# A change to a kernel

A Trainium2 kernel in Tile for eight cores. Each change is traced through the code before it is run; then its result is given, and at the end why.

## The inputs

From the reference program:

~~~python
D_MODEL = 2048
BATCH = 1
SEQ = 256
DEPTH = 1
POOL_WINDOWS = (2, 4, 8, 16)
POOL_GROUPS = 4
POOL_GROUP_DIM = D_MODEL // 16
POOL_WIDTH = POOL_GROUPS * POOL_GROUP_DIM
SB_HEAD_DIM = 128
SB_HEADS = D_MODEL // 256
SB_WIDTH = SB_HEADS * SB_HEAD_DIM
SB_BLOCK = 128
GLA_HEADS = 4
GLA_DK = D_MODEL // 16
GLA_DV = D_MODEL // 16
GLA_KEY_WIDTH = GLA_HEADS * GLA_DK
GLA_WIDTH = GLA_HEADS * GLA_DV
GLA_RANK = 16
GLA_TAU = 16.0
GLA_CHUNK = 64
N_BRANCH = 3
D_FF = ((8 * D_MODEL // 3 + 255) // 256) * 256
RMS_EPS = 1e-6
IN_WIDTHS = (POOL_WIDTH, SB_WIDTH, SB_WIDTH, SB_WIDTH,
             GLA_KEY_WIDTH, GLA_KEY_WIDTH, GLA_WIDTH, GLA_WIDTH, GLA_RANK,
             N_BRANCH * D_MODEL)
IN_COLS = POOL_WIDTH + 3 * SB_WIDTH + 2 * GLA_KEY_WIDTH + 2 * GLA_WIDTH + GLA_RANK + N_BRANCH * D_MODEL
kernel_name = "hybrid_pool_stickbreak_gla_gated"
_first_inputs = setup_float32
_narrow_inputs = setup_float32
~~~

The reference program's inputs, by name, type and shape, before any split over the cores:

~~~text
x: bfloat16 [1, 256, 2048]
c: bfloat16 [1, 2048]
w_ada: bfloat16 [1, 2048, 12288]
b_ada: bfloat16 [1, 12288]
g_norm1: bfloat16 [1, 2048]
w_in: bfloat16 [1, 2048, 11792]
w_pool: bfloat16 [1, 4, 128, 128]
pool_scale: bfloat16 [1, 4, 128]
sb_q_gain: bfloat16 [1, 128]
sb_k_gain: bfloat16 [1, 128]
gla_w_a2: bfloat16 [1, 16, 512]
gla_b_a2: bfloat16 [1, 512]
gla_out_gain: bfloat16 [1, 128]
w_br_pool: bfloat16 [1, 512, 2048]
w_br_sb: bfloat16 [1, 1024, 2048]
w_br_gla: bfloat16 [1, 512, 2048]
w_out: bfloat16 [1, 2048, 2048]
g_norm2: bfloat16 [1, 2048]
w_ff_gate: bfloat16 [1, 2048, 5632]
w_ff_up: bfloat16 [1, 2048, 5632]
w_ff_down: bfloat16 [1, 5632, 2048]
~~~

## The kernel

This version passes the check below. Parts that the changes do not touch are left out, as marked.

~~~python
import numpy as np
import ml_dtypes
from concourse import mybir, bass
import concourse.replica_groups as rg
BF = mybir.dt.bfloat16
F32 = mybir.dt.float32
U8 = mybir.dt.uint8
AF = mybir.ActivationFunctionType
OP = mybir.AluOpType
P = 128
D = 2048
KT = 16
FF = 704
EPS = 1e-6
LEVELS = (64, 32, 16, 8, 4, 2, 1)
RSP = float(P ** -0.5)
def input_shard_spec():
    return {}
def _consts():
    j = np.arange(P)[:, None]
    i = np.arange(P)[None, :]
    lower = (j > i).astype(np.uint8)
# ... lines 23 to 31 left out
    for g, w in enumerate((2, 4, 8, 16)):
        t = np.arange(256)[None, :]
        s = np.arange(256)[:, None]
        m = ((s <= t) & (s > t - w)) / np.minimum(t + 1, w) - (s == t)
        pool[g, :, :256] = m[:128]
# ... lines 37 to 41 left out
def kernel(tc, ins, outs):
# ... lines 43 to 46 left out
    pool_d = nc.inline_tensor(pool_np, name="pool_tab")
    par_d = nc.inline_tensor(par_np, name="par_tab")
    eye_d = nc.inline_tensor(np.eye(P, dtype=np.uint8), name="eye_tab")
    pid = nc.sync.partition_id()
    par = pid % 2
    pg = pid // 2
    vpid = nc.vector.partition_id()
    tpid = nc.tensor.partition_id()
    vpar, tpar = vpid % 2, tpid % 2
    hb, vhb, thb = (pid // 2) % 2, (vpid // 2) % 2, (tpid // 2) % 2
    w_in = ins["w_in"][0]
    w_ada = ins["w_ada"][0]
    x = ins["x"][0]
    last = []
    def after(a, b):
        tc.add_manual_dep(a.ins, b.ins.name,
                          mybir.DependencyInfo(mybir.DependencyClass.Sync, mybir.DependencyReason.DATA), reason="order")
    def wload(dst, src, depth=3, gate=None):
        i_ = nc.sync.dma_start(out=dst, in_=src)
        if gate is not None:
            after(i_, gate)
        elif len(last) >= depth:
            after(i_, last[-depth])
        last.append(i_)
        return i_
    def kload(dst, src, parts=2, gate=None):
        v = src.rearrange("(k p) c -> p k c", p=P)
        n = dst.shape[1] // parts
        for h in range(parts):
            wload(dst[:, h * n:(h + 1) * n, :], v[:, h * n:(h + 1) * n, :], gate=gate if h == 0 else None)
    with tc.sbuf_pool(name="w", bufs=1) as wp, tc.sbuf_pool(name="s", bufs=1) as sp, \
            tc.psum_pool(name="ps", bufs=8) as pp:
        def ps(name, shape=None, dt=F32):
            return pp.tile(shape or [P, 512], dt, name=name, tag="p", bufs=8)
        def w8(name, n=256):
            return wp.tile([P, KT, n], BF, name=name, tag="w8", bufs=6)
        stg = sp.tile([P, P], BF, name="stg")
        nc.vector.memset(stg[:], 0.0)
        eye8 = sp.tile([P, P], U8, name="eye8")
        spid = nc.scalar.partition_id()
        spar = spid % 2
        shb = (spid // 2) % 2
        nc.scalar.dma_start(out=eye8[:], in_=eye_d[:, :])
        nc.scalar.dma_start(out=stg[0:16, :], in_=ins["c"][0].rearrange("(k i) -> k i", i=P))
        wa_own = sp.tile([P, 2, 16], BF, name="wa_own")
        nc.scalar.dma_start(out=stg[32:33, :], in_=ins["sb_q_gain"][:, :])
        nc.scalar.dma_start(out=stg[33:34, :], in_=ins["sb_k_gain"][:, :])
        dmy = sp.tile([P, 1], F32, name="dmy")
        dmo = sp.tile([P, 1], F32, name="dmo")
        nc.vector.memset(dmy[:], 0.0)
        def preload(f):
            nc.scalar.activation(dmo[:], dmy[:], f)
        preload(AF.Tanh)
        gpid = nc.gpsimd.partition_id()
        gpar = gpid % 2
        nc.gpsimd.dma_start(out=stg[35:36, :], in_=ins["gla_out_gain"][:, :])
        nc.gpsimd.dma_start(out=stg[34:35, :], in_=ins["pool_scale"][0, bass.ds(gpid // 2, 1), :])
        nc.gpsimd.dma_start(out=wa_own[:], in_=w_in[bass.ds(gpid * 256, 256), 5632:5648].rearrange("(c p) a -> p c a", p=P))
        xt = []
        for t in range(2):
            xt_ = sp.tile([P, D], BF, name=f"x{t}", tag=f"e{t}")
            wload(xt_[:], x[t * P:(t + 1) * P, :])
            xt.append(xt_)
        bada = ins["b_ada"][0].rearrange("(j r c i) -> j r c i", j=6, r=8, c=2)
        nc.sync.dma_start(out=stg[16:28, :], in_=bada[:, bass.ds(pid, 1)].rearrange("j r c i -> j (r c) i"))
        nc.sync.dma_start(out=stg[28:30, :], in_=ins["g_norm1"][0, bass.ds(pid * 256, 256)].rearrange("(c i) -> c i", i=P))
        nc.sync.dma_start(out=stg[30:32, :], in_=ins["g_norm2"][0, bass.ds(pid * 256, 256)].rearrange("(c i) -> c i", i=P))
        wada = {}
        def load_ada(j):
            wada[j] = w8(f"wada{j}")
            kload(wada[j][:], w_ada[:, bass.ds(pid * 256 + j * D, 256)])
        load_ada(1)
        wada[0] = w8("wada0")
        wada0_src = w_ada[:, bass.ds(pid * 256, 256)].rearrange("(k p) c -> p k c", p=P)
        wload(wada[0][:, 0:12], wada0_src[:, 0:12])
        wload(wada[0][:, 12:16], wada0_src[:, 12:16])
        mod = sp.tile([P, 12], F32, name="mod")
        m1f = sp.tile([P, 20], F32, name="m1")
        m1 = m1f[:].bitcast(BF)
        m1rf = sp.tile([P, 8, 20], F32, name="m1r")
        m1r = m1rf[:].bitcast(BF)
        g4 = sp.tile([P, 4, 256], BF, name="g4")
        sg = sp.tile([P, 256], BF, name="sg")
        qk = sp.tile([P, 2, 256], F32, name="qk")
        snd = sp.tile([P, 256], F32, name="snd", tag="k1", bufs=2)
        vn = sp.tile([P, 2, 256], BF, name="vn")
        snv = sp.tile([P, 256], BF, name="snv")
        ys = [sp.tile([P, 256], BF, name=f"ys{i}") for i in range(2)]
        yr = [sp.tile([P, 8, 256], BF, name=f"yr{i}") for i in range(2)]
        ms = [sp.tile([P, 2, P], BF, name=f"ms{t}") for t in range(2)]
        mr = [sp.tile([P, 8, 2, P], BF, name=f"mr{t}") for t in range(2)]
        XW = (129, 130)
        xsf = [sp.tile([P, XW[t]], F32, name=f"xs{t}") for t in range(2)]
        xs = [b[:].bitcast(BF) for b in xsf]
        xrf = [sp.tile([P, 8, XW[t]], F32, name=f"xr{t}") for t in range(2)]
        xr = [b[:].bitcast(BF) for b in xrf]
        os_ = [sp.tile([P, 256], BF, name=f"os{t}") for t in range(2)]
        or_ = [mr[t][:].rearrange("p r c f -> p r (c f)") for t in range(2)]
        fr = [yr[t][:].rearrange("p r f -> p (r f)").rearrange("p (c r f) -> p c r f", c=2, r=8) for t in range(2)]
        wblk = {}
        def load_blk(name, off, width=P):
            if width == 256:
                wblk[name] = w8(name)
                kload(wblk[name][:], w_in[:, bass.ds(off, width)])
            else:
                wblk[name] = wp.tile([P, KT, width], BF, name=f"w_{name}", tag="w4", bufs=6)
                kload(wblk[name][:], w_in[:, bass.ds(off, width)])
        wA = w8("wA", 272)
        wA_src = w_in[:, bass.ds(pid // 4 * 256 + (1 - hb * par) * (hb * 1024 + par * 512 + 3584), 256)].rearrange("(k p) c -> p k c", p=P)
        wload(wA[:, 0:12, 0:256], wA_src[:, 0:12])
        cst8 = sp.tile([P, 17 * P], U8, name="cst8")
        pmat = sp.tile([P, 384], BF, name="pmat")
        parc = sp.tile([P, 2], F32, name="parc")
        wa2 = sp.tile([16, P], BF, name="wa2")
        ba2 = sp.tile([1, P], BF, name="ba2")
        wpool = sp.tile([P, P], BF, name="wpool")
        nc.sync.dma_start(out=wa2[:], in_=ins["gla_w_a2"][0][:, bass.ds(pg * 128, 128)])
        nc.sync.dma_start(out=ba2[:], in_=ins["gla_b_a2"][:, bass.ds(pg * 128, 128)])
        nc.sync.dma_start(out=parc[:], in_=par_d[bass.ds(pid, 1)].rearrange("g s t -> (g s) t"))
        wload(wA[:, 12:16, 0:256], wA_src[:, 12:16])
        gA = len(last) - 1
        wload(cst8[:], cst_d[:, :])
        load_blk("X", pg * 256 + par * 1024 + 512, 256)
        nc.sync.dma_start(out=wpool[:], in_=ins["w_pool"][0][bass.ds(pg, 1)].rearrange("g c d -> (g c) d"))
        nc.sync.dma_start(out=pmat[:], in_=pool_d[bass.ds(pg, 1)].rearrange("g s t -> (g s) t"))
        load_blk("C", pg * 128 + par * (pg * 128 - 2560) + 5120, 256)
        xo = sp.tile([P, 2, 256], BF, name="xo")
        for j in range(2):
            load_blk(f"G{j}", pid * 256 + (5648 + j * D), 256)
        ident = sp.tile([P, P], F32, name="ident")
        identb = sp.tile([P, P], BF, name="identb")
        nc.vector.tensor_copy(out=identb[:], in_=eye8[:])
        nc.vector.tensor_copy(out=ident[:], in_=eye8[:])
        ones = sp.tile([P, P], BF, name="ones")
        nc.vector.memset(ones[:], 1.0)
        mhalf = sp.tile([P, 2], F32, name="mhalf")
        nc.vector.memset(mhalf[:], -0.5)
        col = sp.tile([P, 40], F32, name="col")
        th = sp.tile([P, KT], F32, name="th")
        hc = sp.tile([P, KT], F32, name="hc")
        cT = sp.tile([P, KT], BF, name="cT")
        qgs = sp.tile([P, 1], F32, name="qgs")
        BAD, G1, G2, QG, KG, PSC, OG = 16, 28, 30, 32, 33, 34, 35
        def small():
            pst = ps("pst", [P, P], BF)
            nc.tensor.transpose(pst[:], stg[:], identb[:])
            nc.vector.tensor_copy(out=col[:], in_=pst[:, 0:40])
            nc.scalar.activation(th[:], col[:, 0:16], AF.Tanh, scale=0.5)
            nc.vector.tensor_scalar(out=hc[:], in0=col[:, 0:16], scalar1=0.5, scalar2=None, op0=OP.mult)
            nc.vector.scalar_tensor_tensor(out=cT[:], in0=th[:], scalar=1.0, in1=hc[:], op0=OP.add, op1=OP.mult)
            nc.vector.tensor_scalar(out=qgs[:], in0=col[:, QG:QG + 1], scalar1=RSP, scalar2=None, op0=OP.mult)
        def rsqrt_mean(buf):
            nc.gpsimd.tensor_tensor(out=buf, in0=buf, in1=mhalf[:, 0:buf.shape[-1]], op=OP.pow)
        def ada(j, dst=None):
            pm = [ps(f"pm{c}") for c in range(2)]
            for k in range(KT):
                for c in range(2):
                    nc.tensor.matmul(pm[c][:, 0:1], wada[j][:, k, c * P:(c + 1) * P], cT[:, k:k + 1],
                                     start=(k == 0), stop=(k == KT - 1))
            dst = mod[:, 2 * j:2 * j + 2] if dst is None else dst
            for c in range(2):
                i = BAD + 2 * j + c
                w_ = nc.vector.tensor_tensor(out=dst[:, c:c + 1], in0=pm[c][:, 0:1], in1=col[:, i:i + 1], op=OP.add)
            return w_
        shared = [m1rf[:], g4[:, 1:4], qk[:, 1], vn[:, 1]] + [b[:] for b in yr + mr + xrf]
        with tc.collective(replica_groups=[list(range(8))], shared_outs=shared, sems=17) as cc:
            sems = list(cc.sems)
            def bcast(dst, src, repeat=None, rearrange=None):
                s = sems.pop()
                inc = cc.remote_dma_broadcast_einops(dst, src, remote_sem=s, repeat=repeat, rearrange=rearrange)
                cc.wait_inc(s, inc, acquire=[dst])
            blks = [nc.cur_bb.bb]
            def swap(dst, *sends):
                s = sems.pop()
                for arm in tc.SwitchCoreId([mybir.EngineType.Pool], n=128):
                    for xor, to, src in sends:
                        peer = rg.get_cc_xor_peer_info(arm.logical, xor)
                        cc.remote_dma(to, src, remote_sem=s, pid=peer.peer_pid, routing_id=peer.peer_routing_id, dma_engine_mask=peer.peer_dma_mask)
                blks.append(nc.cur_bb.bb)
                cc.wait_inc(s, 16 * len(sends), acquire=[dst])
            ss = sp.tile([P, 2, 2], F32, name="ss")
            xns = [sp.tile([P, D], BF, name=f"xn{t}", tag=f"e{2 + t}") for t in range(2)]
            rs1 = sp.tile([P, 2], F32, name="rs1")
            xnT = sp.tile([P, KT, 256], BF, name="xnT")
            for t in range(2):
# ... lines 232 to 234 left out
                r_ = rs1[:, t:t + 1]
                nc.gpsimd.tensor_tensor(out=r_, in0=ss[:, t, 0:1], in1=ss[:, t, 1:2], op=OP.add)
                nc.gpsimd.tensor_scalar(out=r_, in0=r_, scalar1=1.0 / D, scalar2=EPS, op0=OP.mult, op1=OP.add)
                rsqrt_mean(r_)
            for t in range(2):
                nc.vector.tensor_scalar(out=xns[t][:], in0=xt[t][:], scalar1=rs1[:, t:t + 1], scalar2=None, op0=OP.mult)
            small()
            for t in range(2):
                nc.gpsimd.tensor_copy(out=xo[:, t, :], in_=xt[t][:, bass.ds(gpid * 256, 256)])
            for t in range(2):
                for q in range(2):
                    pt = ps("ptx", [P, 8, P], BF)
                    for i in range(8):
                        k = q * 8 + i
                        nc.tensor.transpose(pt[:, i, :], xns[t][:, k * P:(k + 1) * P], identb[:])
                    dst = xnT[:, q * 8:q * 8 + 8, t * P:(t + 1) * P]
                    if q == 0:
                        nc.scalar.copy(out=dst, in_=pt[:])
                    else:
                        nc.vector.tensor_copy(out=dst, in_=pt[:])
            ada(1)
            nc.vector.scalar_tensor_tensor(out=m1f[:, 0:2], in0=mod[:, 2:4], scalar=1.0, in1=col[:, G1:G1 + 2], op0=OP.add, op1=OP.mult)
            m1b = nc.vector.tensor_copy(out=m1[:, 8:40], in_=wa_own[:].rearrange("p c a -> p (c a)"))
            a0w = ada(0, m1f[:, 2:4])
            after(last[gA], a0w)
            bcast(m1rf[:], m1f[:], repeat="R p f -> S p R f")
            pwm = ps("pwm")
            for _ in range(7):
                nc.tensor.matmul(pwm[:], identb[:], xnT[:, 0:2, :].rearrange("p k t -> p (k t)"), start=True, stop=True)
            nc.gpsimd.tensor_copy(out=wA[:, :, 256:272].rearrange("p (r c) a -> p r c a", c=2), in_=m1r[:, :, 8:40].rearrange("p r (c a) -> p r c a", c=2))
            hT = sp.tile([P, KT, 256], BF, name="hT")
            who = "DADDADDADDADDADP"
            for k in range(KT):
                r, c = divmod(k, 2)
                sc, sh = m1rf[:, r, c:c + 1], m1rf[:, r, 2 + c:3 + c]
                if who[k] == "A":
                    nc.scalar.activation(hT[:, k, :], xnT[:, k, :], AF.Identity, scale=sc, bias=sh)
                else:
                    e_ = nc.vector if who[k] == "D" else nc.gpsimd
                    e_.tensor_scalar(out=hT[:, k, :], in0=xnT[:, k, :], scalar1=sc, scalar2=sh, op0=OP.mult, op1=OP.add)
            cst = sp.tile([P, 17 * P], BF, name="cst")
            nc.gpsimd.tensor_copy(out=cst[:, 0:9 * P], in_=cst8[:, 0:9 * P])
            preload(AF.Softplus)
            late = sp.tile([P, 2048], F32, name="late", tag="xnT")
            x1n = late[:, 768:1280].rearrange("p (t c) -> p t c", t=2)
            act = [late[:, t * 384:(t + 1) * 384].bitcast(BF).rearrange("p (m t) -> p m t", m=6) for t in range(2)]
            for t in range(2):
                nc.gpsimd.memset(act[t][64:P, 0, :], 0.0)
            v2 = sp.tile([P, 2], F32, name="v2")
            gah = sp.tile([P, 2], F32, name="gah")
            AW = (P, P + 1)
            sx2 = [sp.tile([P, 2, P], BF, name=f"sx2{t}") for t in range(2)]
            fs = [sp.tile([P, 2, 8, P], BF, name=f"fs{t}", tag=f"e{1 + 2 * t}") for t in range(2)]
            def projT(name, c, p_):
                for k in range(KT):
                    nc.tensor.matmul(p_[:, 0:256], wblk[name][:, k, c * P:(c + 1) * P], hT[:, k, :], start=(k == 0), stop=(k == KT - 1))
                    yield
# ... lines 292 to 306 left out
            def fill(n):
                for _ in range(n):
                    if next(queue, 1) == 1:
                        return
            def bc(ap, n):
                return ap.unsqueeze(1).to_broadcast([P, n, P])
            pA = [ps(f"pA{t}") for t in range(2)]
            for k in range(KT):
                for t in range(2):
                    nc.tensor.matmul(pA[t][:, 0:272], hT[:, k, t * P:(t + 1) * P], wA[:, k, :], start=(k == 0), stop=(k == KT - 1))
            lo = sp.tile([P, 2, 16], BF, name="lo")
            for t in range(2):
                nc.vector.tensor_copy(out=lo[:, t, :], in_=pA[t][:, 256:272])
            for t in range(2):
                nc.scalar.copy(out=g4[:, 0, t * P:(t + 1) * P], in_=pA[t][:, bass.ds(shb * P, P)])
            for t in range(2):
                nc.vector.tensor_copy(out=sg[:, t * P:(t + 1) * P], in_=pA[t][:, bass.ds((1 - vhb) * P, P)])
            pX1 = [ps(f"pX1{t}") for t in range(2)]
            fill(6)
            plo = ps("plo", [P, 256], BF)
            lowT = sp.tile([16, 256], BF, name="lowT")
# ... lines 328 to 330 left out
            swap(g4[:, 1:4], (1, g4[:, 1], g4[:, 0]), (2, g4[:, 2], sg[:]), (3, g4[:, 3], sg[:]))
            nc.gpsimd.tensor_copy(out=cst[:, 9 * P:], in_=cst8[:, 9 * P:])
            fill(5)
            pX = ps("pX")
            for t in range(2):
                o = pX[:, t * P:(t + 1) * P]
                nc.tensor.matmul(o, lowT[:, t * P:(t + 1) * P], wa2[:], start=True, stop=False)
                nc.tensor.matmul(o, ones[0:1, :], ba2[:], start=False, stop=True)
            gn = sp.tile([P, 256], BF, name="gn")
            nc.scalar.activation(gn[:], pX[:, 0:256], AF.Softplus, scale=-1.0)
            preload(AF.Exp)
            fill(21)
            for t in range(2):
                w_ = nc.vector.tensor_copy(out=snd[:, t * P:(t + 1) * P], in_=pX1[t][:, bass.ds((1 - vpar) * P, P)])
            for t in range(2):
                nc.scalar.copy(out=qk[:, 0, t * P:(t + 1) * P], in_=pX1[t][:, bass.ds(spar * P, P)])
            ssq = sp.tile([P, 4], F32, name="ssq")
            rqk = sp.tile([P, 4], F32, name="rqk")
            sqj = sp.tile([P, P], BF, name="sqj")
            def sumsq(b):
                for t in range(2):
                    nc.scalar.activation(sqj[:], qk[:, b, t * P:(t + 1) * P], AF.Square, accum_out=ssq[:, 2 * b + t:2 * b + t + 1])
                r_ = ssq[:, 2 * b:2 * b + 2]
                nc.gpsimd.tensor_scalar(out=r_, in0=r_, scalar1=1.0 / P, scalar2=EPS, op0=OP.mult, op1=OP.add)
                rsqrt_mean(r_)
            swap(qk[:, 1], (1, qk[:, 1], snd[:]))
            sumsq(0)
            sbm = sp.tile([P, 384], BF, name="sbm")
# ... lines 359 to 361 left out
            sbn = sp.tile([P, 384], F32, name="sbn")
            nc.gpsimd.tensor_scalar(out=sbn[:], in0=sbm[:], scalar1=-1.0, scalar2=30000.0, op0=OP.add, op1=OP.mult)
            E = sp.tile([P, 2, 8, P], BF, name="E", tag="e0")
            qe = sp.tile([P, 2, 8, P], BF, name="qe", tag="e1")
            ke = sp.tile([P, 2, 8, P], BF, name="ke", tag="e2")
            gt_ = sp.tile([P, D], BF, name="gt", tag="e3")
# ... lines 368 to 381 left out
            qkg = sp.tile([P, 512], BF, name="qkg")
# ... lines 383 to 392 left out
            qks = sp.tile([P, 2, 2, P], F32, name="qks")
# ... lines 394 to 402 left out
            qn = sp.tile([P, 256], F32, name="qn", tag="k2", bufs=2)
            kn = sp.tile([P, 256], F32, name="kn", tag="k2", bufs=2)
# ... lines 405 to 428 left out
            wl = wp.tile([P, KT, 896], BF, name="wl")
# ... lines 430 to 435 left out
            for i in range(6):
                t_ = wp.tile([P, D], BF, name=f"wd{i}", tag="w4", bufs=6)
# ... lines 438 to 443 left out
            thr = sp.tile([P, 256], F32, name="thr", tag="k3")
            nc.scalar.activation(thr[:].rearrange("p (t f) -> p t f", t=2), pC[:, :, 0:P], AF.Tanh, scale=0.5)
            preload(AF.Softplus)
            sr = sp.tile([P, 256], F32, name="sr")
# ... lines 448 to 452 left out
            sm = sp.tile([P, 2, 8, P], BF, name="sm", tag="e0")
# ... lines 454 to 469 left out
            spz = sp.tile([P, 384], F32, name="spz", tag="m15", bufs=2)
            lb = sp.tile([P, 384], F32, name="lb", tag="m15", bufs=2)
            lkm = sp.tile([P, 384], BF, name="lkm")
# ... lines 473 to 482 left out
            aw = sp.tile([P, 384], BF, name="aw")
            nc.scalar.activation(aw[:], lb[:], AF.Exp)
            scores(0)
            def uv(t):
                return g4[:, bass.ds(2 - 2 * thb, 1), t * P:(t + 1) * P].rearrange("p o f -> p (o f)")
# ... lines 488 to 490 left out
            plT = sp.tile([P, 256], BF, name="plT")
            nc.scalar.copy(out=plT[:], in_=pP[:, 0:256])
            sc2 = sp.tile([P, 2], F32, name="sc2")
# ... lines 494 to 498 left out
            sx = sp.tile([P, P], BF, name="sx")
# ... lines 500 to 502 left out
            def vnt(t):
                return vn[:, bass.ds(1 - tpar, 1), t * P:(t + 1) * P].rearrange("p o f -> p (o f)")
            nc.tensor.matmul(pY[:, 0:P], vnt(0), aw[:, 0:P], start=True, stop=True)
            nc.tensor.matmul(pY[:, P:256], vnt(0), aw[:, P:256], start=True, stop=False)
            nc.tensor.matmul(pY[:, P:256], vnt(1), aw[:, 256:384], start=False, stop=True)
            nc.scalar.copy(out=ys[0][:], in_=pY[:, 0:256])
            bcast(yr[0][:], ys[0][:], repeat="R p f -> S p R f")
            pP2 = ps("pP2")
            nc.tensor.matmul(pP2[:, 0:256], wpool[:], plT[:], start=True, stop=True)
            yp = sp.tile([P, 256], F32, name="yp", tag="k3")
            nc.vector.tensor_scalar(out=yp[:], in0=pP2[:, 0:256], scalar1=sc2[:, 0:1], scalar2=None, op0=OP.mult)
            fill(8)
            pO = ps("pO")
            for t in range(2):
                dst = pO[:, t * P:(t + 1) * P]
                for l in range(8):
                    nc.tensor.matmul(dst, sm[:, t, l, :], uv(t), start=(l == 0), stop=(l == 7 and t == 0))
                if t == 1:
                    nc.tensor.matmul(dst, sx[:], uv(0), start=False, stop=True)
            sso = sp.tile([P, 2], F32, name="sso")
            for t in range(2):
                nc.scalar.activation(sqj[:], pO[:, t * P:(t + 1) * P], AF.Square, scale=RSP, accum_out=sso[:, t:t + 1])
            nc.gpsimd.tensor_scalar(out=sso[:], in0=sso[:], scalar1=1.0 / P, scalar2=EPS, op0=OP.mult, op1=OP.add)
            rsqrt_mean(sso[:])
            yn = sp.tile([P, 256], BF, name="yn")
            for t in range(2):
                ts_ = slice(t * P, (t + 1) * P)
                nc.vector.scalar_tensor_tensor(out=yn[:, ts_], in0=pO[:, ts_], scalar=sso[:, t:t + 1], in1=sr[:, ts_], op0=OP.mult, op1=OP.mult)
            fill(20)
            pyT = ps("pyT", [P, 256], BF)
            for t in range(2):
                nc.tensor.transpose(pyT[:, t * P:(t + 1) * P], yn[:, t * P:(t + 1) * P], identb[:])
            w_ = nc.vector.scalar_tensor_tensor(out=ys[1][:], in0=pyT[:], scalar=sc2[:, 1:2], in1=yp[:], op0=OP.mult, op1=OP.add)
            after(last[gates[0]], w_)
            bcast(yr[1][:], ys[1][:], repeat="R p f -> S p R f")
            fill(1000)
            pto = ps("pto", [P, 2, 256], BF)
# ... lines 540 to 542 left out
            xx = sp.tile([P, 4, 256], F32, name="xx", tag="e0")
            xoT, x1T = xx[:, 0:2], xx[:, 2:4]
            nc.vector.tensor_copy(out=xoT, in_=pto[:])
            def br(t):
                tok = slice(t * P, (t + 1) * P)
                for c in range(2):
                    pb = ps("pb")
                    cs = slice(c * P, (c + 1) * P)
                    srcs = ((1, [(r, r, 0) for r in range(8)]), (0, [(12 + g, 2 * g + 1, 1) for g in range(4)]),
                            (2, [(8 + g, 2 * g, 1) for g in range(4)]))
                    for b, lst in srcs:
                        for n, (wk, r, j) in enumerate(lst):
                            nc.tensor.matmul(pb[:, b * P:(b + 1) * P], wbr[:, wk, cs], yr[j][:, r, tok], start=(n == 0), stop=(n == len(lst) - 1))
                    mg = sp.tile([P, 3, P], BF, name="mg", tag="m15", bufs=2)
                    nc.vector.scalar_tensor_tensor(out=mg[:], in0=gt[:, c, :, tok], scalar=1.0, in1=pb[:, 0:384].rearrange("p (b t) -> p b t", b=3),
                                                   op0=OP.add, op1=OP.mult)
                    nc.vector.tensor_tensor(out=mg[:, 0], in0=mg[:, 0], in1=mg[:, 1], op=OP.add)
                    w_ = nc.vector.tensor_tensor(out=ms[t][:, c, :], in0=mg[:, 0], in1=mg[:, 2], op=OP.add)
                after(last[gates[1 + t]], w_)
                bcast(mr[t][:], ms[t][:], repeat="R p c f -> S p R c f")
            def wo(t, c):
                tok = slice(t * P, (t + 1) * P)
                aw_ = AW[t]
                po = ps("po")
                for k in range(KT):
                    r, cc_ = divmod(k, 2)
                    nc.tensor.matmul(po[:, 0:P], wout[:, k, c * P:(c + 1) * P], mr[t][:, r, cc_, :], start=(k == 0), stop=(k == KT - 1))
                nc.vector.scalar_tensor_tensor(out=x1T[:, c, tok], in0=po[:, 0:P], scalar=gah[:, c:c + 1], in1=xoT[:, c, tok], op0=OP.mult, op1=OP.add)
                nc.scalar.activation(sx2[t][:, c], x1T[:, c, tok], AF.Square)
                nc.vector.tensor_scalar(out=xs[t][:, c * aw_:c * aw_ + P], in0=x1T[:, c, tok], scalar1=v2[:, c:c + 1], scalar2=None, op0=OP.mult)
            def wo_send(t):
                aw_ = AW[t]
                pq = ps("pq")
                for c in range(2):
                    nc.tensor.matmul(pq[:, 0:1], sx2[t][:, c, :], ones[:, 0:1], start=(c == 0), stop=(c == 1))
                w_ = nc.vector.tensor_copy(out=xsf[t][:, aw_:aw_ + 1], in_=pq[:, 0:1])
                after(last[gates[3 + t]], w_)
                bcast(xrf[t][:], xsf[t][:], repeat="R p f -> S p R f")
            def warm(n):
                pw = ps("pw")
                for _ in range(n):
                    nc.tensor.matmul(pw[:, 0:256], identb[:], identb[:].unsqueeze(1).to_broadcast([P, 2, P]), start=True, stop=True)
            br(0)
            br(1)
            ada(4)
            nc.vector.scalar_tensor_tensor(out=v2[:], in0=mod[:, 8:10], scalar=1.0, in1=col[:, G2:G2 + 2], op0=OP.add, op1=OP.mult)
            ada(2)
            nc.vector.tensor_scalar(out=gah[:], in0=mod[:, 4:6], scalar1=0.5, scalar2=None, op0=OP.mult)
            warm(5)
            wo(0, 0)
            wo(0, 1)
# ... lines 594 to 604 left out
            def col_src(src):
                cb = sp.tile([P, P], F32, name="cb", bufs=2)
                nc.vector.tensor_copy(out=cb[:], in_=src.to_broadcast([P, P]))
                return cb
            def col_out(dst, cb):
                pc = ps("pc")
                nc.tensor.matmul(pc[:, 0:P], cb[:], ident[:], start=True, stop=True)
                nc.vector.tensor_copy(out=dst, in_=pc[:, 0:P])
            def col_bcast(dst, src):
                col_out(dst, col_src(src))
            shc = sp.tile([P, 2, 6], F32, name="shc")
            rsb = [late[:, 1536 + t * P:1664 + t * P] for t in range(2)]
            def rs2(t):
                s8 = sp.tile([P, 1], F32, name="s8", bufs=2)
                nc.vector.reduce_sum(out=s8[:], in_=xrf[t][:, :, AW[t]:AW[t] + 1].rearrange("p r o -> p (r o)"), axis=mybir.AxisListType.X)
                nc.gpsimd.tensor_scalar(out=s8[:], in0=s8[:], scalar1=1.0 / D, scalar2=EPS, op0=OP.mult, op1=OP.add)
                rsqrt_mean(s8[:])
                return s8
            def ffmm(t, lhs):
                p_ = ps("pf")
                for k in range(KT):
                    r, c = divmod(k, 2)
                    nc.tensor.matmul(p_[:, 0:AW[t]], lhs(k), xr[t][:, r, c * AW[t]:(c + 1) * AW[t]], start=(k == 0), stop=(k == KT - 1))
                return p_
            SLt = sp.tile([P, 2048], F32, name="SLt", tag="hT")
            SL = [SLt[:, t * 768:(t + 1) * 768].rearrange("p (m t) -> p m t", m=6) for t in range(2)]
            def gate_mm(t, j):
                if j < 2:
                    return ffmm(t, lambda k: wg[:, k, j * P:j * P + P])
                return ffmm(t, lambda k: wl[:, k, (j - 2) * P:(j - 1) * P])
            def gate_post(t, j, p_):
                n = 64 if j == 5 else P
                if t == 1 and j > 1:
                    nc.vector.tensor_copy(out=shc[:, 0, j:j + 1], in_=p_[:, P:P + 1])
                tg = sp.tile([P, P], F32, name="tg", bufs=3)
                nc.vector.tensor_tensor(out=tg[0:n], in0=p_[0:n, 0:P], in1=rsb[t][0:n, :], op=OP.mult)
                nc.scalar.activation(SL[t][64:P, j, :], tg[0:64], AF.Silu, bias=shc[0:64, 0, j:j + 1])
                if n == P:
                    nc.scalar.activation(SL[t][0:64, j + 1, :], tg[64:P], AF.Silu, bias=shc[64:P, 0, j:j + 1])
            def up_mm(t, m):
                if m < 4:
                    return ffmm(t, lambda k: wl[:, k, 384 + m * P:512 + m * P])
                return ffmm(t, lambda k: wu[:, k, (m - 4) * P:(m - 3) * P])
            def up_post(t, m, p_):
                a0 = 64 if m == 0 else 0
                if t == 1 and m:
                    nc.vector.tensor_copy(out=shc[:, 1, m:m + 1], in_=p_[:, P:P + 1])
                sh = shc[a0:P, 1, m:m + 1] if m else shc[a0:P, 0, 5:6]
                tu = sp.tile([P, P], F32, name="tu", bufs=5)
                nc.vector.tensor_tensor(out=tu[a0:P], in0=p_[a0:P, 0:P], in1=rsb[t][a0:P, :], op=OP.mult)
                nc.vector.scalar_tensor_tensor(out=act[t][0:P - a0, m, :], in0=tu[a0:P], scalar=sh, in1=SL[t][a0:P, m, :], op0=OP.add, op1=OP.mult)
            def down(t, c, mid=None):
                for q in range(2):
                    last_ = q == 1 and (t, c) == (0, 1)
                    pds = [ps("pd") for _ in range(2 if last_ else 1)]
                    for i in range(4):
                        s = 4 * q + i
                        pd = pds[i // 2 if last_ else 0]
                        for m in range(6):
                            nc.tensor.matmul(pd[:, i * P:(i + 1) * P], wd[m][:, s * 256 + c * P:s * 256 + c * P + P], act[t][:, m, :],
                                             start=(m == 0), stop=(m == 5))
                    if q == 0 and mid:
                        mid()
                    dst = fs[t][:, c, 4 * q:4 * q + 4, :].rearrange("p s t -> p (s t)")
                    if last_:
                        for h in range(2):
                            w_ = nc.scalar.copy(out=dst[:, h * 256:(h + 1) * 256], in_=pds[h][:, h * 256:(h + 1) * 256])
                    elif q:
                        w_ = nc.scalar.copy(out=dst, in_=pd[:])
                    else:
                        nc.vector.tensor_copy(out=dst, in_=pd[:])
                bcast(fr[t][:, c], fs[t][:, c], rearrange="R p S c -> S p R c")
                return w_
            dga = sp.tile([P, 2, P], BF, name="dga")
            fsum = sp.tile([P, 2, P], BF, name="fsum")
            def fin1():
                pf = ps("pfin")
                for c in range(2):
                    nc.tensor.matmul(pf[:, c * P:(c + 1) * P], fsum[:, c, :], dga[:, c, :], start=True, stop=True)
                nc.vector.tensor_tensor(out=os_[1][:], in0=pf[:, 0:256], in1=x1n[:, 1, :], op=OP.add)
                bcast(or_[1], os_[1][:], repeat="R p f -> S p R f")
            def fin0():
                pf = ps("pfin")
                for c in range(2):
                    if c == 1:
                        warm(12)
                    for r in range(8):
                        nc.tensor.matmul(pf[:, c * P:(c + 1) * P], fr[0][:, c, r, :], dga[:, c, :], start=(r == 0), stop=(r == 7))
                    cs = slice(c * P, (c + 1) * P)
                    nc.vector.tensor_tensor(out=os_[0][:, cs], in0=pf[:, cs], in1=x1n[:, 0, cs], op=OP.add)
                for h in range(2):
                    q = slice(h * 64, h * 64 + 64)
                    bcast(or_[0][q], os_[0][q], repeat="R p f -> S p R f")
            def store(t):
                st = []
                for h in range(2 - t):
                    q = slice(h * 64, h * 64 + 64) if t == 0 else slice(0, P)
                    st.append(nc.sync.dma_start(out=out[t * P + q.start:t * P + q.stop, :], in_=or_[t][q].rearrange("p r c -> p (r c)")))
                return st
            p0 = [gate_mm(0, j) for j in range(2)]
# ... lines 705 to 713 left out
            for j in range(2):
                gate_post(1, j, p1[j])
            pg_ = {(t, j): ps("pf") for j in (2, 3, 4) for t in range(2)}
            for q in range(4):
                for j in (2, 3, 4):
# ... lines 719 to 726 left out
            for t in range(2):
                nc.vector.tensor_copy(out=x1n[:, t, :], in_=px1[t][:, 0:256])
            pu = {(t, j): ps("pf") for j in (5, 6) for t in range(2)}
            for q in range(4):
                for j in (5, 6):
# ... lines 732 to 741 left out
            for m in range(2, 6):
                for t in (1, 0):
                    up_post(t, m, up_mm(t, m))
            down(1, 0)
            ada(5)
            for c in range(2):
                nc.vector.tensor_scalar(out=dga[:, c, :], in0=identb[:], scalar1=mod[:, 10 + c:11 + c], scalar2=None, op0=OP.mult)
            down(1, 1)
            down(0, 0)
            for c in range(2):
                with nc.allow_low_precision("sum of eight bf16 partials, rounded once"):
                    nc.vector.reduce_sum(out=fsum[:, c, :], in_=fr[1][:, c].rearrange("p r t -> p t r"), axis=mybir.AxisListType.X)
            lastw = down(0, 1, fin1)
            after(store(1)[0], lastw)
            fin0()
            store(0)
        kinds = {"InstTensorLoad", "InstMemset", "InstMatmult", "InstActivation", "InstTensorTensor", "InstTensorScalarPtr", "InstTensorCopy", "InstTensorReduce",
                 "InstRemoteDMABroadcastHostgenTriggerAnt"}
        for bb in blks:
            prev = {}
            for i_ in list(bb.instructions):
# ... lines 763 to 765 left out
                if e_ in prev:
                    tc.add_manual_dep(i_, prev[e_], mybir.DependencyInfo(mybir.DependencyClass.NoSync, mybir.DependencyReason.DATA), reason="order")
                prev[e_] = i_.name
~~~

## The check

Each version is built for the chip and then run in the instruction-level simulator with its race detector on. The run must end, and the outputs must be finite and agree with the reference within bounds. A version can fail by a data race, a semaphore race, a deadlock, NaN or inf, wrong values, a read of memory that it has not written, or a refusal by the build. The simulator fills memory that was never written with NaN and refuses most reads of bytes that still belong to an earlier tile. Tile gives a tile its slot at its first write; tiles of one tag take their slots in the order in which the code first writes them, while other ready work may be reordered; a deadlock over slots is found when the kernel is built.

## Change 1, to the kernel above

~~~diff
--- before.py
+++ after.py
@@ -50,10 +50,7 @@
     pid = nc.sync.partition_id()
     par = pid % 2
     pg = pid // 2
-    vpid = nc.vector.partition_id()
-    tpid = nc.tensor.partition_id()
-    vpar, tpar = vpid % 2, tpid % 2
-    hb, vhb, thb = (pid // 2) % 2, (vpid // 2) % 2, (tpid // 2) % 2
+    hb = (pid // 2) % 2
     w_in = ins["w_in"][0]
     w_ada = ins["w_ada"][0]
     x = ins["x"][0]
@@ -80,25 +77,30 @@
             return pp.tile(shape or [P, 512], dt, name=name, tag="p", bufs=8)
         def w8(name, n=256):
             return wp.tile([P, KT, n], BF, name=name, tag="w8", bufs=6)
-        stg = sp.tile([P, P], BF, name="stg")
-        nc.vector.memset(stg[:], 0.0)
-        eye8 = sp.tile([P, P], U8, name="eye8")
-        spid = nc.scalar.partition_id()
-        spar = spid % 2
-        shb = (spid // 2) % 2
-        nc.scalar.dma_start(out=eye8[:], in_=eye_d[:, :])
-        nc.scalar.dma_start(out=stg[0:16, :], in_=ins["c"][0].rearrange("(k i) -> k i", i=P))
-        wa_own = sp.tile([P, 2, 16], BF, name="wa_own")
-        nc.scalar.dma_start(out=stg[32:33, :], in_=ins["sb_q_gain"][:, :])
-        nc.scalar.dma_start(out=stg[33:34, :], in_=ins["sb_k_gain"][:, :])
         dmy = sp.tile([P, 1], F32, name="dmy")
         dmo = sp.tile([P, 1], F32, name="dmo")
         nc.vector.memset(dmy[:], 0.0)
         def preload(f):
             nc.scalar.activation(dmo[:], dmy[:], f)
         preload(AF.Tanh)
+        stg = sp.tile([P, P], BF, name="stg")
+        nc.vector.memset(stg[:], 0.0)
+        eye8 = sp.tile([P, P], U8, name="eye8")
+        nc.scalar.dma_start(out=eye8[:], in_=eye_d[:, :])
+        nc.scalar.dma_start(out=stg[0:16, :], in_=ins["c"][0].rearrange("(k i) -> k i", i=P))
+        nc.scalar.dma_start(out=stg[32:33, :], in_=ins["sb_q_gain"][:, :])
+        nc.scalar.dma_start(out=stg[33:34, :], in_=ins["sb_k_gain"][:, :])
+        ones = sp.tile([P, P], BF, name="ones")
+        nc.vector.memset(ones[:], 1.0)
+        mhalf = sp.tile([P, 2], F32, name="mhalf")
+        nc.vector.memset(mhalf[:], -0.5)
+        spid = nc.scalar.partition_id()
+        vpid = nc.vector.partition_id()
+        tpid = nc.tensor.partition_id()
         gpid = nc.gpsimd.partition_id()
-        gpar = gpid % 2
+        vpar, tpar, spar, gpar = vpid % 2, tpid % 2, spid % 2, gpid % 2
+        vhb, thb, shb = (vpid // 2) % 2, (tpid // 2) % 2, (spid // 2) % 2
+        wa_own = sp.tile([P, 2, 16], BF, name="wa_own")
         nc.gpsimd.dma_start(out=stg[35:36, :], in_=ins["gla_out_gain"][:, :])
         nc.gpsimd.dma_start(out=stg[34:35, :], in_=ins["pool_scale"][0, bass.ds(gpid // 2, 1), :])
         nc.gpsimd.dma_start(out=wa_own[:], in_=w_in[bass.ds(gpid * 256, 256), 5632:5648].rearrange("(c p) a -> p c a", p=P))
@@ -153,7 +155,7 @@
                 kload(wblk[name][:], w_in[:, bass.ds(off, width)])
         wA = w8("wA", 272)
         wA_src = w_in[:, bass.ds(pid // 4 * 256 + (1 - hb * par) * (hb * 1024 + par * 512 + 3584), 256)].rearrange("(k p) c -> p k c", p=P)
-        wload(wA[:, 0:12, 0:256], wA_src[:, 0:12])
+        wload(wA[:, 0:8, 0:256], wA_src[:, 0:8])
         cst8 = sp.tile([P, 17 * P], U8, name="cst8")
         pmat = sp.tile([P, 384], BF, name="pmat")
         parc = sp.tile([P, 2], F32, name="parc")
@@ -163,7 +165,7 @@
         nc.sync.dma_start(out=wa2[:], in_=ins["gla_w_a2"][0][:, bass.ds(pg * 128, 128)])
         nc.sync.dma_start(out=ba2[:], in_=ins["gla_b_a2"][:, bass.ds(pg * 128, 128)])
         nc.sync.dma_start(out=parc[:], in_=par_d[bass.ds(pid, 1)].rearrange("g s t -> (g s) t"))
-        wload(wA[:, 12:16, 0:256], wA_src[:, 12:16])
+        wload(wA[:, 8:16, 0:256], wA_src[:, 8:16])
         gA = len(last) - 1
         wload(cst8[:], cst_d[:, :])
         load_blk("X", pg * 256 + par * 1024 + 512, 256)
@@ -177,10 +179,6 @@
         identb = sp.tile([P, P], BF, name="identb")
         nc.vector.tensor_copy(out=identb[:], in_=eye8[:])
         nc.vector.tensor_copy(out=ident[:], in_=eye8[:])
-        ones = sp.tile([P, P], BF, name="ones")
-        nc.vector.memset(ones[:], 1.0)
-        mhalf = sp.tile([P, 2], F32, name="mhalf")
-        nc.vector.memset(mhalf[:], -0.5)
         col = sp.tile([P, 40], F32, name="col")
         th = sp.tile([P, KT], F32, name="th")
         hc = sp.tile([P, KT], F32, name="hc")
@@ -209,7 +207,7 @@
                 w_ = nc.vector.tensor_tensor(out=dst[:, c:c + 1], in0=pm[c][:, 0:1], in1=col[:, i:i + 1], op=OP.add)
             return w_
         shared = [m1rf[:], g4[:, 1:4], qk[:, 1], vn[:, 1]] + [b[:] for b in yr + mr + xrf]
-        with tc.collective(replica_groups=[list(range(8))], shared_outs=shared, sems=17) as cc:
+        with tc.collective(replica_groups=[list(range(8))], shared_outs=shared, sems=18) as cc:
             sems = list(cc.sems)
             def bcast(dst, src, repeat=None, rearrange=None):
                 s = sems.pop()
@@ -277,9 +275,6 @@
             preload(AF.Softplus)
             late = sp.tile([P, 2048], F32, name="late", tag="xnT")
             x1n = late[:, 768:1280].rearrange("p (t c) -> p t c", t=2)
-            act = [late[:, t * 384:(t + 1) * 384].bitcast(BF).rearrange("p (m t) -> p m t", m=6) for t in range(2)]
-            for t in range(2):
-                nc.gpsimd.memset(act[t][64:P, 0, :], 0.0)
             v2 = sp.tile([P, 2], F32, name="v2")
             gah = sp.tile([P, 2], F32, name="gah")
             AW = (P, P + 1)
@@ -560,6 +555,10 @@
                     w_ = nc.vector.tensor_tensor(out=ms[t][:, c, :], in0=mg[:, 0], in1=mg[:, 2], op=OP.add)
                 after(last[gates[1 + t]], w_)
                 bcast(mr[t][:], ms[t][:], repeat="R p c f -> S p R c f")
+            act = [sp.tile([P, 6, P], BF, name="act0", tag="e2"),
+                   late[:, 0:384].bitcast(BF).rearrange("p (m t) -> p m t", m=6)]
+            for t in range(2):
+                nc.gpsimd.memset(act[t][64:P, 0, :], 0.0)
             def wo(t, c):
                 tok = slice(t * P, (t + 1) * P)
                 aw_ = AW[t]
@@ -653,27 +652,30 @@
                 tu = sp.tile([P, P], F32, name="tu", bufs=5)
                 nc.vector.tensor_tensor(out=tu[a0:P], in0=p_[a0:P, 0:P], in1=rsb[t][a0:P, :], op=OP.mult)
                 nc.vector.scalar_tensor_tensor(out=act[t][0:P - a0, m, :], in0=tu[a0:P], scalar=sh, in1=SL[t][a0:P, m, :], op0=OP.add, op1=OP.mult)
-            def down(t, c, mid=None):
-                for q in range(2):
-                    last_ = q == 1 and (t, c) == (0, 1)
-                    pds = [ps("pd") for _ in range(2 if last_ else 1)]
-                    for i in range(4):
-                        s = 4 * q + i
-                        pd = pds[i // 2 if last_ else 0]
-                        for m in range(6):
-                            nc.tensor.matmul(pd[:, i * P:(i + 1) * P], wd[m][:, s * 256 + c * P:s * 256 + c * P + P], act[t][:, m, :],
-                                             start=(m == 0), stop=(m == 5))
-                    if q == 0 and mid:
-                        mid()
-                    dst = fs[t][:, c, 4 * q:4 * q + 4, :].rearrange("p s t -> p (s t)")
-                    if last_:
-                        for h in range(2):
-                            w_ = nc.scalar.copy(out=dst[:, h * 256:(h + 1) * 256], in_=pds[h][:, h * 256:(h + 1) * 256])
-                    elif q:
-                        w_ = nc.scalar.copy(out=dst, in_=pd[:])
-                    else:
-                        nc.vector.tensor_copy(out=dst, in_=pd[:])
-                bcast(fr[t][:, c], fs[t][:, c], rearrange="R p S c -> S p R c")
+            def down(t, c, mid=None, parts=1):
+                n = P // parts
+                for h in range(parts):
+                    tok = slice(h * n, (h + 1) * n)
+                    for q in range(2):
+                        split = 2 if q == 1 and h == 1 else 1
+                        pds = [ps("pd") for _ in range(split)]
+                        for i in range(4):
+                            s = 4 * q + i
+                            pd = pds[i * split // 4]
+                            for m in range(6):
+                                nc.tensor.matmul(pd[:, i * n:(i + 1) * n], wd[m][:, s * 256 + c * P:s * 256 + c * P + P], act[t][:, m, tok],
+                                                 start=(m == 0), stop=(m == 5))
+                        if h == 0 and q == 0 and mid:
+                            mid()
+                        for e in range(split):
+                            g = 4 // split
+                            dst = fs[t][:, c, 4 * q + e * g:4 * q + e * g + g, tok]
+                            src = pds[e][:, e * g * n:(e + 1) * g * n].rearrange("p (s t) -> p s t", s=g)
+                            if q:
+                                w_ = nc.scalar.copy(out=dst, in_=src)
+                            else:
+                                nc.vector.tensor_copy(out=dst, in_=src)
+                    bcast(fr[t][:, c, :, tok], fs[t][:, c, :, tok], rearrange="R p S c -> S p R c")
                 return w_
             dga = sp.tile([P, 2, P], BF, name="dga")
             fsum = sp.tile([P, 2, P], BF, name="fsum")
@@ -684,17 +686,22 @@
                 nc.vector.tensor_tensor(out=os_[1][:], in0=pf[:, 0:256], in1=x1n[:, 1, :], op=OP.add)
                 bcast(or_[1], os_[1][:], repeat="R p f -> S p R f")
             def fin0():
-                pf = ps("pfin")
-                for c in range(2):
-                    if c == 1:
-                        warm(12)
-                    for r in range(8):
-                        nc.tensor.matmul(pf[:, c * P:(c + 1) * P], fr[0][:, c, r, :], dga[:, c, :], start=(r == 0), stop=(r == 7))
-                    cs = slice(c * P, (c + 1) * P)
-                    nc.vector.tensor_tensor(out=os_[0][:, cs], in0=pf[:, cs], in1=x1n[:, 0, cs], op=OP.add)
-                for h in range(2):
+                pf = [ps("pfin") for _ in range(3)]
+                def send(h):
                     q = slice(h * 64, h * 64 + 64)
+                    nc.vector.tensor_tensor(out=os_[0][q, P:256], in0=pf[1 + h][q, 0:P], in1=x1n[q, 0, P:256], op=OP.add)
                     bcast(or_[0][q], os_[0][q], repeat="R p f -> S p R f")
+                for r in range(8):
+                    nc.tensor.matmul(pf[0][:, 0:P], fr[0][:, 0, r, :], dga[:, 0, :], start=(r == 0), stop=(r == 7))
+                nc.vector.tensor_tensor(out=os_[0][:, 0:P], in0=pf[0][:, 0:P], in1=x1n[:, 0, 0:P], op=OP.add)
+                warm(5)
+                for r in range(8):
+                    nc.tensor.matmul(pf[1][0:64, 0:P], fr[0][:, 1, r, 0:64], dga[:, 1, :], start=(r == 0), stop=(r == 7))
+                send(0)
+                warm(3)
+                for r in range(8):
+                    nc.tensor.matmul(pf[2][:, 0:P], fr[0][:, 1, r, :], dga[:, 1, :], start=(r == 0), stop=(r == 7))
+                send(1)
             def store(t):
                 st = []
                 for h in range(2 - t):
@@ -751,7 +758,7 @@
             for c in range(2):
                 with nc.allow_low_precision("sum of eight bf16 partials, rounded once"):
                     nc.vector.reduce_sum(out=fsum[:, c, :], in_=fr[1][:, c].rearrange("p r t -> p t r"), axis=mybir.AxisListType.X)
-            lastw = down(0, 1, fin1)
+            lastw = down(0, 1, fin1, 2)
             after(store(1)[0], lastw)
             fin0()
             store(0)
~~~

### Trace

1. Diff in order.
 - (a) `vpid`, `tpid` and their parities move down; `hb` stays.
 - (b) `dmy`/`preload`, `stg`, `ones`, `mhalf` and `wa_own` are reordered, with the same shapes.
 - (c) The `wA` load splits at k=8 instead of 12.
 - (d) `sems` goes from 17 to 18.
 - (e) `act[0]` becomes its own tile on tag `e2`; `act[1]` moves to `late[:, 0:384]`; their memsets move to after `br` is defined.
 - (f) `down` gains `parts`, with token halves, 1 or 2 PSUM tiles per quarter and one broadcast per half.
 - (g) `fin0` uses three PSUM tiles and a 64-row matmul.
 - (h) The last call is `down(0, 1, fin1, 2)`.

2. (a), (b): is any moved name read too early? In the printed code `vpid`, `tpid`, `vpar`, `vhb`, `thb` are first used in `pA`, `pX1` and `uv`, far below. `spid` serves `shb` and `spar`, also below. `gpid` is defined before the `pool_scale` DMA, and `wa_own` before its DMA. `pid`, `par`, `pg`, `hb` feed the sync loads and remain in place. `nc.vector.memset(dmy[:], 0.0)` precedes `preload(AF.Tanh)`. `nc.vector.memset(stg[:], 0.0)` still precedes every DMA into `stg`, so rows 36..127 are zeros when `nc.tensor.transpose(pst[:], stg[:], identb[:])` reads them. `ones` and `mhalf` keep single writers ahead of their readers. Nothing is read under a name without a writer.

3. (c): slices 0:8 and 8:16 cover k=0..15, columns 0:256. Columns 256:272 still come from the Pool copy out of `m1r`. The number of `wload` calls is unchanged, so `gA` and the depth-3 links point at the same positions. `after(last[gA], a0w)` makes the second load wait for `ada(0)`. Could that be circular, since sync-queue DMAs follow it? `ada(0)` needs `wada[0]`, `cT` and `col`, all fed by loads issued earlier (`wada0`, the `stg` rows), plus `eye8` on the scalar queue. No input of `a0w` sits behind the gated load, so the wait is met.

4. (d): count the pops. `swap`: g4, qk, and presumably vn in a left-out stretch (`vn[:, 1]` is in `shared`): 3. `bcast`: m1, yr×2, mr×2, xr×2 make 7. `fin1` 1, `fin0` 2. `down`: three calls at one each and one call at two make 5. Total 3+7+1+2+5 = 18. The old sum with four `down` broadcasts is 17, which agrees with the old constant and so supports the unseen swap. Every semaphore is popped once, in the same code order on all cores, so no wait can be met by another transfer's increment.

5. (e), tag `e2` holds `xn0`, then `ke` (4096 B), then `act0` (6·128·2 = 1536 B). The slot is already as large as the largest, so no space is added. When does `act0` get its slot? At the Pool memset of `act[0][64:P, 0, :]`, which stands after `pO` and before `br(0)`. `ke`'s consumers are in partly left-out code (`scores` among them), but `pO` consumes all of `sm`, levels 0..7 for both t, and `fill(1000)` drains the queue before the memset. No printed line reads `ke` after the memset, and no printed tile takes `e2` later. `fs` uses `e1` and `e3`. Thus no printed reader of `ke` waits behind the memset.

6. Is `late` still sound? Tag `xnT` has `xnT` and `late`, each 8192 B. The memset on `act[1]` is now a later write; `xnT`'s readers (`pwm`, `hT`) are earlier in code. Ranges in fp32 words: `act[1]` 0:384, `x1n` 768:1280, `rsb` 1536:1792, all disjoint. Is every element of `act` written before `down` reads m=0..5 on all 128 rows? For m=0, `up_post` has a0=64 and writes rows 0:64; the memset writes 64:128. For m=1..5 it writes rows 0:128. m=2..5 are printed for both t; m=0 and 1 lie in left-out unchanged lines. The write ranges meet exactly at row 64, so there is neither gap nor overlap.

7. (f) with `parts=1`: n=128, h=0, `split` is 1 for both q. `pds[i * 1 // 4]` is `pds[0]` for i=0..3; columns i·128 fill 512 fp32, one bank. `dst` is [P,4,128] and `src` is `pds[0][:, 0:512]` viewed as s=4. The broadcast slice 0:128 equals the old `fr[t][:, c]`.

8. With `parts=2`: n=64.
 - h=0,q=0: columns 0:64 .. 192:256 of one tile; `fin1` runs once, then the vector copy goes to `fs[0][:,1,0:4,0:64]`.
 - h=0,q=1: the scalar copy fills s=4..7; then the broadcast of tokens 0:64.
 - h=1,q=0: tokens 64:128, vector copy.
 - h=1,q=1: split=2, index i·2//4 = 0,0,1,1. `pds[0]` gets columns 0:128 and `pds[1]` gets 128:256. For e=1, g=2, `src` is `pds[1][:, 128:256]`, exactly what i=2,3 wrote; `dst` is s=6,7.

 No unwritten PSUM column is read. Groups in one bank run one after another and each finishes its m=0..5 before the next `start`; the Trainium skill's page on PSUM says a later `first_mm` clears bits, not data, so finished sums survive.

9. Can the first half's send collide with the second half? The source of h=0 is tokens 0:64 in each 128-token row, while copies of h=1 write 64:128: byte-disjoint. At the receiver, sender R writes `fr[0][:, 1, R, 0:64]`, later `[.., 64:128]`. `pf[1]` reads only 0:64 behind the first `wait_inc(..., acquire=[dst])`. `pf[2]` reads all 128 tokens, and its overlap with the second destination puts it behind both waits. The Trainium skill does not cover the broadcast's shape limits; per-peer blocks were already row slices of a [P,8,128] view, so only the run shrinks, from 256 B to 128 B.

10. Could a remote write land in a peer's `yr[0]` or `mr[0]` still in use? `fr[0]` data depends on `xr[0]` from all peers, each sent after that peer's `wo(0)`, which needed `mr[0]` from everyone, sent after their `br(0)`. But `yr[0]` is also read by `br(1)`. `fr[0]` derives on Tensor from work after `fr[1]`, whose inputs need `xr[1]`, hence every peer's `mr[1]`, sent after every `br(1)`. `fin0`'s first send needs `fr[0]` tokens 0:64 from all peers, so every peer has long finished `wo(0)`. The split breaks none of these chains.

11. (g): `pf[1][0:64, 0:P]` has K=128, M=64, N=128, starting at partition 0: legal. `send(0)` adds rows 0:64 of `pf[1]` (PSUM) and `x1n` (SBUF), one PSUM input. `send(1)` reads rows 64:128 of `pf[2]`, written by M=128. Columns 0:128 of `os_[0]` come from the `pf[0]` add before either send; the halves are different partitions, so the first DMA's bytes are not rewritten.

12. Do PSUM slots stall? First writes run pf0, pw, pf1, pw, pf2: five tiles on eight slots, after the `pd` tiles whose copies precede. `warm` tiles have no reader and free after their matmuls. Vector reads and Tensor writes are on separate tiles, hence separate banks. On every core each wait follows its own send of the same piece, with `fin1` between in identical order, so no core holds back what a peer awaits.

13. Weighing: no fault was found. The riskiest new access is the half-token broadcast into `fr[0][:, 1, :, tok]`; it is closed by `bcast(fr[t][:, c, :, tok], fs[t][:, c, :, tok], ...)` taking its own semaphore and acquiring exactly the slice read by `fr[0][:, 1, r, 0:64]`. The residual doubt is unseen users of `e2`. The forecast is a pass.

Verdict before the run: it passes the check (chance of passing: 83 in 100).

### Result

The version passed the check.

## Why change 1 passed

A near version deadlocked:

~~~text
concourse.bass_interp.DeadlockException: Deadlock detected!
Tile ke_1013 (needed by I-1052, InstTensorTensor from kernel.py::386) is waiting for a slot of tag 'e2' of pool 's' (bufs=1); all of that tag's slots are held by act0_380.
If the tiles on a line above must be live at the same time, raise bufs= for their tag or give some of them another tag.
Core 0, ins I-1076, InstTensorScalarPtr from kernel.py::396 deadlocked waiting for instruction I-1052, InstTensorTensor from kernel.py::386 to start in instruction I-1076
Core 0, ins I-1077, InstTensorScalarPtr from kernel.py::396 deadlocked waiting for instruction I-1076, InstTensorScalarPtr from kernel.py::396 to start in instruction I-1077
[cut]
~~~

From that version to this one:

~~~diff
--- before.py
+++ after.py
@@ -276,8 +276,4 @@
             late = sp.tile([P, 2048], F32, name="late", tag="xnT")
             x1n = late[:, 768:1280].rearrange("p (t c) -> p t c", t=2)
-            act = [sp.tile([P, 6, P], BF, name="act0", tag="e2"),
-                   late[:, 0:384].bitcast(BF).rearrange("p (m t) -> p m t", m=6)]
-            for t in range(2):
-                nc.gpsimd.memset(act[t][64:P, 0, :], 0.0)
             v2 = sp.tile([P, 2], F32, name="v2")
             gah = sp.tile([P, 2], F32, name="gah")
@@ -560,4 +556,8 @@
                 after(last[gates[1 + t]], w_)
                 bcast(mr[t][:], ms[t][:], repeat="R p c f -> S p R c f")
+            act = [sp.tile([P, 6, P], BF, name="act0", tag="e2"),
+                   late[:, 0:384].bitcast(BF).rearrange("p (m t) -> p m t", m=6)]
+            for t in range(2):
+                nc.gpsimd.memset(act[t][64:P, 0, :], 0.0)
             def wo(t, c):
                 tok = slice(t * P, (t + 1) * P)
~~~

The change could most easily have broken on tag `e2` of pool `s`, which the message reports as `bufs=1`. `xn0`, `ke` and `act0` share that one slot. Tile gives a tile its slot at its first write, and tiles of one tag are first written in code order (the rule of the check). For `act0` that write is `nc.gpsimd.memset(act[t][64:P, 0, :], 0.0)`.

In the near version the memset stood right after `x1n = ...`, before `ke` is written. So `act0` took the slot after `xn0`. It is freed only after its last reader, the `down` matmuls. Those need `act` from `up_post`, hence `xr`, `mr`, `yr`, `sm` and, likely through the left-out `scores`, `ke` itself. The message says it: `ke_1013 (needed by I-1052, InstTensorTensor ...) is waiting for a slot of tag 'e2'`, held by `act0_380`; I-1076 and I-1077 then wait behind I-1052.

In this version the same four lines stand after `br`, past `pO` and `fill(1000)`. The order is `xn0`, `ke`, `act0`, and each holder can be released before the next takes the slot.

In the kernel before the change, both `act` tiles were views of `late` on tag `xnT`, so the early memset took no `e2` slot.

The trace in hindsight. The forecast was right. Step 5 decided it: it placed the first write of `act0` at the Pool memset, after `pO`. The recounts agree: 18 semaphores (3+7+1+2+5), 4096 and 1536 bytes, and columns 128:256 for the last `pds[1]`.

Step 13 ranked the half-token broadcast as the riskiest access and left `e2` as residual doubt; the near version's run shows `e2` was where it broke.

Step 5 rested on left-out lines for the last reader of `ke`, step 4 for the third `swap`, and step 6 for m=0 and 1. The pass settles these for the checker, as well as the half-token broadcast shape doubted in step 9. The chip was not run.

To carry over. When a tile is moved onto a single-slot tag shared with other tiles, find its first write, a memset included, and check that it comes after the writes and reads of every other tile of that tag that its own data depends on.
